# A change to a kernel

A Trainium2 kernel in Tile for eight cores. Each change is traced through the code before it is run; then its result is given, and at the end why.

## The inputs

From the reference program:

~~~python
D_MODEL = 1024
BATCH = 1
SEQ = 1024
DEPTH = 1
GRID_W = 64
CTX_LEN = 256
NA_HEADS = 8
NA_DH = 64
NA_W = NA_HEADS * NA_DH
NA_KH = 8
NA_KW = 16
GDN_HEADS = 4
GDN_DK = 128
GDN_DV = 128
GDN_W = GDN_HEADS * GDN_DV
GDN_QKV_W = 2 * GDN_HEADS * GDN_DK + GDN_W
GDN_CHUNK = 64
CONV_K = 5
ROPE_AXIS_DIM = GDN_DK // 2
ROPE_BASE = 10000.0
EPS = 1e-6
MIX_W = NA_W + GDN_W
IN_WIDTHS = (NA_W, NA_W, NA_W, NA_W, GDN_QKV_W, GDN_W, 2 * GDN_HEADS, 2 * GDN_HEADS)
IN_DIM = sum(IN_WIDTHS)
IN_SPLITS = tuple(int(s) for s in np.cumsum(IN_WIDTHS)[:-1])
kernel_name = 'hybrid_natten_gdn_diffusion_block'
_drawn_inputs = setup_float32
def setup_float32(seed: int = 0) -> dict:
    key = jax.random.key(0)
    ks = jax.random.split(key, 16)
    f32 = jnp.float32
    nrm = lambda kk, shape, s: jax.random.normal(kk, shape, f32) * s
    x = nrm(ks[0], (BATCH, SEQ, D_MODEL), 1.0)
    c = nrm(ks[1], (BATCH, D_MODEL), 1.0)
    ctx = nrm(ks[2], (BATCH, CTX_LEN, D_MODEL), 1.0)
    c_ctx = nrm(ks[3], (D_MODEL,), 1.0)
    w_ada = nrm(ks[4], (DEPTH, D_MODEL, 3 * D_MODEL), 0.5 * D_MODEL ** -0.5)
    b_ada = nrm(ks[5], (DEPTH, 3 * D_MODEL), 0.01)
    g_pre = 1.0 + nrm(ks[6], (DEPTH, D_MODEL), 0.02)
    g_post = 1.0 + nrm(ks[7], (DEPTH, D_MODEL), 0.02)
    w_in = nrm(ks[8], (DEPTH, D_MODEL, IN_DIM), D_MODEL ** -0.5)
    conv_w = nrm(ks[9], (DEPTH, CONV_K, GDN_QKV_W), CONV_K ** -0.5)
    rpb = nrm(ks[10], (DEPTH, NA_HEADS, 2 * NA_KH - 1, 2 * NA_KW - 1), 0.1)
    A_log = jnp.log(jax.random.uniform(ks[11], (DEPTH, 2, GDN_HEADS), f32, 1.0, 16.0))
    dt = jnp.exp(jax.random.uniform(ks[12], (DEPTH, 2, GDN_HEADS), f32,
                                    math.log(1e-3), math.log(1e-1)))
    dt_bias = dt + jnp.log(-jnp.expm1(-dt))
    gdn_norm_w = 1.0 + nrm(ks[13], (DEPTH, GDN_DV), 0.02)
    w_out = nrm(ks[14], (DEPTH, MIX_W, D_MODEL), MIX_W ** -0.5)
    return {'x': x, 'c': c, 'ctx': ctx, 'c_ctx': c_ctx, 'w_ada': w_ada, 'b_ada': b_ada,
            'g_pre': g_pre, 'g_post': g_post, 'w_in': w_in, 'conv_w': conv_w, 'rpb': rpb,
            'A_log': A_log, 'dt_bias': dt_bias, 'gdn_norm_w': gdn_norm_w, 'w_out': w_out}
def setup_float32(seed=0):
    import zlib
    import numpy as np
    out = dict(_drawn_inputs(seed))
    spreads = {}
    factors = {'b_ada': 4.821, 'g_pre': 6.551, 'g_post': 8.0, 'rpb': 8.0, 'gdn_norm_w': 8.0}
    for name, (base, spread) in spreads.items():
        noise = np.random.default_rng([zlib.crc32(name.encode()), seed]).standard_normal(out[name].shape)
        drawn = base * np.exp(spread * noise) if base else spread * noise
        out[name] = jnp.asarray(drawn.astype(out[name].dtype))
    for name, factor in factors.items():
        out[name] = (out[name] * factor).astype(out[name].dtype)
    return out
def setup_inputs():
    return {k: jnp.asarray(v).astype(jnp.bfloat16) for k, v in setup_float32(0).items()}
~~~

## The kernel

This version passes the check below. Parts that the changes do not touch are left out, as marked.

~~~python
import numpy as np
import ml_dtypes
from concourse import mybir
import concourse.bass as bass
from concourse.libnrt import get_dma_mask_from_physical, logical_to_physical_core_id
from concourse.kernels.custom_comms.mesh import (
    tile_mesh_allgather_device,
    tile_mesh_alltoall_device,
)
AF = mybir.ActivationFunctionType
ALU = mybir.AluOpType
AX = mybir.AxisListType
BF = mybir.dt.bfloat16
HF = mybir.dt.float16
F32 = mybir.dt.float32
NEG = -1.0e30
G8 = [list(range(8))]
KSET = [(0, 4), (0, 4), (0, 5), (1, 6), (2, 7), (3, 8), (4, 8), (4, 8)]
LEVELS = [1, 2, 4, 8, 16, 32, 64]
def input_shard_spec():
    a8 = ("core_a", "core_b", "hbm")
    return {"w_ada": (None, None, a8), "x": (None, a8, None), "ctx": (None, a8, None)}
def _bf(a):
    return np.ascontiguousarray(np.asarray(a, np.float32).astype(ml_dtypes.bfloat16))
def _hf(a):
    return np.ascontiguousarray(np.asarray(a, np.float32).astype(np.float16))
def _mkap(ap, dims):
    from concourse.ap import AP
    return AP(tensor=ap.tensor, offset=ap.offset, ap=dims)
def _peers(arm):
    base = arm.logical - arm.logical % 8
    def to(r):
        ph = logical_to_physical_core_id(base + r, arm.node_id_4)
        return ph % 8, get_dma_mask_from_physical(int(arm) % 128, ph)
    return arm.logical % 8, to
def _arrivals(arm):
    base = arm.logical - arm.logical % 8
    me = int(arm) % 128
    return sum(bin(get_dma_mask_from_physical(logical_to_physical_core_id(base + q, arm.node_id_4), me)).count("1") for q in range(8))
def _tables():
# ... lines 41 to 53 left out
    C = np.concatenate([np.cos(ar), np.cos(ar), np.cos(ac), np.cos(ac)], 1)
    S = np.concatenate([-np.sin(ar), np.sin(ar), -np.sin(ac), np.sin(ac)], 1)
# ... lines 56 to 61 left out
    tri = (j[:, None] <= j[None, :]).astype(np.float32)
    t["tri"] = tri
    sel = np.zeros((10, 10, 128), np.float32)
    for n in range(10):
        sel[n, n] = 16.0
# ... lines 67 to 87 left out
def kernel(tc, ins, outs):
    nc = tc.nc
    out = outs[0]
    T = _tables()
    D = {k: nc.inline_tensor(v, name="tb_" + k) for k, v in T.items()}
    sy = nc.sync
    from contextlib import ExitStack
    with ExitStack() as es:
# ... lines 96 to 98 left out
        dp = es.enter_context(tc.tile_pool(name="dp", bufs=1, space=bass.MemoryType.DRAM))
        tmp = es.enter_context(tc.sbuf_pool(name="tmp", bufs=1))
        def bank(dt=F32, name="b"):
            return ps.tile([128, 512 if dt == F32 else 1024], dt, name=name, tag="b")
        def t_(shape, dt=HF, name=None, tag=None):
            return sb.tile(shape, dt, name=name, tag=tag or name)
        aq = nc.scalar
        cb = t_([128, 384], BF, name="cb")
        sy.dma_start(out=cb[:], in_=D["cb"][:, :])
        identb, revb, negm = cb[:, 0:128], cb[:, 128:256], cb[:, 256:384]
# ... lines 109 to 115 left out
        sy.dma_start(out=wada[:], in_=ins["w_ada"][0].rearrange("(k p) n -> p k n", p=128))
        xt = t_([128, 1024], BF, name="xt")
        sy.dma_start(out=xt[:], in_=ins["x"][0])
        ct = t_([32, 1024], BF, name="ct")
        sy.dma_start(out=ct[:], in_=ins["ctx"][0])
        ch = t_([128, 704], name="ch")
        ident, rev = ch[:, 0:128], ch[:, 128:256]
        lmask = ch[:, 256:704].rearrange("p (l c) -> p l c", l=7)
        sy.dma_start(out=ch[:], in_=D["ch"][:, :])
        pid = sy.partition_id()
        dr = sy.snap(pid % 2)
        hd = sy.snap(pid // 2)
        pid_v = nc.vector.partition_id()
        dr_v = nc.vector.snap(pid_v % 2)
# ... lines 130 to 134 left out
        bcol = nc.vector.snap(dr_v * 4 + pid_v // 2)
        wv = ins["w_in"][0].rearrange("(k p) n -> p k n", p=128)
        wg = t_([128, 8, 3, 128], BF, name="wg")
        cwr = t_([15, 128], BF, name="cwr")
        gpr = t_([8, 128], BF, name="gpr")
        alog = t_([128, 2], BF, name="alog")
        def ldg(s):
            sy.dma_start(out=wg[:, :, s, :], in_=wv[:, :, bass.ds(hd * 128 + (2048 + 512 * s), 128)])
        sy.dma_start(out=alog[:, 0:1], in_=ins["A_log"][0].rearrange("d h -> (d h)")[bass.ds(dr * 4 + hd, 1)].partition_broadcast(128))
        sy.dma_start(out=alog[:, 1:2], in_=ins["dt_bias"][0].rearrange("d h -> (d h)")[bass.ds(dr * 4 + hd, 1)].partition_broadcast(128))
        ldg(1)
        for s in range(3):
            sy.dma_start(out=cwr[s * 5:(s + 1) * 5, :], in_=ins["conv_w"][0, :, bass.ds(hd * 128 + 512 * s, 128)])
        sy.dma_start(out=gpr[:], in_=ins["g_post"][0].rearrange("(k p) -> k p", p=128))
        ldg(0)
        ldg(2)
        perm = t_([128, 128], name="perm")
        sy.dma_start(out=perm[:], in_=D["perm"][bass.ds(dr, 1)].rearrange("o p n -> (o p) n"))
        dirf = t_([128, 130], F32, name="dirf")
        sy.dma_start(out=dirf[:], in_=D["dirf"][bass.ds(dr, 1)].rearrange("o p n -> (o p) n"))
        permf = dirf[:, 0:128]
# ... lines 156 to 163 left out
        ones_b = t_([128, 128], name="ones_b")
# ... lines 165 to 168 left out
        scr = dp.tile([1, 640], BF, name="scr")
        Brev = t_([128, 14, 64], BF, name="Brev")
        sel = t_([10, 1280], name="sel")
        nmask = t_([128, 12, 128], BF, name="nmask")
        def warm(n, rhs):
            wm = bank(F32, "wm")
            w = rhs.shape[-1]
            for _ in range(n):
                last = nc.tensor.matmul(wm[:, 0:w], identb, rhs, start=True, stop=True)
            return last
# ... lines 179 to 183 left out
        def pt_(shape, name, dt=F32):
            return sb.tile(shape, dt, name=name)
# ... lines 186 to 207 left out
        junk = tmp.tile([128, 1024], BF, name="junk", tag="junk", bufs=2)
        junk2 = tmp.tile([128, 1024], BF, name="junkb", tag="junk", bufs=2)
        nc.scalar.activation(out=junk[:, 0:512], in_=xt[:, 0:512], func=AF.Square, accum_out=ss[:, 0:1])
        nc.vector.scalar_tensor_tensor(out=junk2[:, 0:512], in0=xt[:, 512:1024], scalar=1.0, in1=xt[:, 512:1024],
                                       op0=ALU.mult, op1=ALU.mult, accum_out=ss[:, 1:2])
        cwp = bank(F32, "cwp")
        nc.tensor.matmul(cwp[:, 0:15], cwr[:], identb[0:15, 0:15], start=True, stop=True)
        gpp = bank(BF, "gpp")
        nc.tensor.transpose(gpp[:, 0:8], gpr[:], identb[0:8, 0:8])
        rsx = t_([128, 1], F32, name="rsx")
        rsc = t_([32, 1], F32, name="rsc")
        nc.scalar.activation(out=junk[0:32, 512:1024], in_=ct[:, 0:512], func=AF.Square, accum_out=ss[0:32, 2:3])
        nc.vector.scalar_tensor_tensor(out=junk2[0:32, 512:1024], in0=ct[:, 512:1024], scalar=1.0, in1=ct[:, 512:1024],
                                       op0=ALU.mult, op1=ALU.mult, accum_out=ss[0:32, 3:4])
# ... lines 222 to 229 left out
        pX = [ps2.tile([128, 1024], F32, name=f"pX{i}", tag="na") for i in range(2)]
        pC = bank(F32, "pC")
        def px_(k):
            return pX[k // 2 % 2][:, (k // 4 * 2 + k % 2) * 128:(k // 4 * 2 + k % 2) * 128 + 128]
# ... lines 234 to 238 left out
        madd = t_([128, 24, 2], F32, name="madd")
# ... lines 240 to 258 left out
        with tc.collective(replica_groups=G8, sems=5, stream="hT", shared_outs=[h[:] for h in hT] + [hTc[:]]) as cc:
# ... lines 260 to 267 left out
                cc.wait_inc(cc.sems[h], incs[h], acquire=[hT[h][:]])
            cc.wait_inc(cc.sems[4], incs[4], acquire=[hTc[:]])
        wqk = t_([128, 8, 128], BF, name="wqk")
        wtm = t_([128, 8, 208], BF, name="wtm")
        ropet = t_([128, 1024], name="ropet")
        tri = t_([128, 128], F32, name="tri")
        gnw = t_([128, 128], BF, name="gnw")
        wout = t_([128, 8, 1024], BF, name="wout")
        with tc.issue_after(trig.ins):
            for w_ in (wqk, wtm, ropet, tri, gnw, wout, nmask, sel):
                nc.gpsimd.memset(w_[(slice(0, 1),) + (slice(None),) + (slice(0, 1),) * (len(w_.shape) - 2)], 0.0)
            nc.gpsimd.dma_start(out=scr[:, :], in_=zpad[:])
        sy.dma_start(out=wtm[:, :, 0:64], in_=wv[:, :, bass.ds(pid * 64 + 1024, 64)])
        sy.dma_start(out=wtm[:, :, 80:144], in_=wv[:, :, bass.ds(pid * 64 + 1536, 64)])
        sy.dma_start(out=wtm[:, :, 144:208], in_=wv[:, :, bass.ds(pid * 64 + 3584, 64)])
        sy.dma_start(out=wtm[:, :, 64:80], in_=wv[:, :, 4096:4112])
        rope = ropet[:].rearrange("p (t a c) -> p t a c", t=2, a=4)
        sy.dma_start(out=ropet[:], in_=D["rope"][bass.ds(dr, 1)].rearrange("o p n -> (o p) n"))
        sy.dma_start(out=wqk[:, :, 0:64], in_=wv[:, :, bass.ds(pid * 64, 64)])
        sy.dma_start(out=wqk[:, :, 64:128], in_=wv[:, :, bass.ds(pid * 64 + 512, 64)])
        sy.dma_start(out=tri[:], in_=D["tri"][:, :])
        sy.dma_start(out=gnw[:], in_=ins["gdn_norm_w"][0].partition_broadcast(128))
        sy.dma_start(out=scr[0, 48:48 + 465], in_=ins["rpb"][0, bass.ds(pid, 1)].rearrange("o a b -> o (a b)"))
        sy.dma_start(out=sel[:], in_=D["sel"][:, :])
        sy.dma_start(out=nmask[:], in_=D["nmask"][:, :, :])
        for a2 in range(2):
            off = 48 + (-6 - (1 - a2) + 7) * 31 + (0 - 63 + 15)
            src = _mkap(scr[0, off:off + 1], [[1, 64], [31, 14], [1, 64]])
            sy.dma_start(out=Brev[a2 * 64:(a2 + 1) * 64, :, :], in_=src)
        sy.dma_start(out=wout[:], in_=ins["w_out"][0].rearrange("(k p) n -> p k n", p=128))
        wd = t_([128, 15, 128], name="wd")
        es2 = ExitStack()
        es2.enter_context(tc.issue_after(hsd.ins))
        cw = t_([128, 15], F32, name="cw")
        nc.vector.tensor_copy(out=cw[:], in_=cwp[:, 0:15])
        for a in (5, 6, 7, 8, 9, 0, 1, 2, 3, 4, 10, 11, 12, 13, 14):
            nc.vector.tensor_scalar(out=wd[:, a, :], in0=ident, scalar1=cw[:, a:a + 1], scalar2=None, op0=ALU.mult)
        al = pt_([128, 2], "al")
        nc.vector.tensor_copy(out=al[:], in_=alog[:])
        ggc = pt_([128, 8], "ggc")
        nc.vector.tensor_tensor(out=ggc[:], in0=gpp[:, 0:8], in1=madd[:, 16:24, 0], op=ALU.mult)
        gdg = t_([128, 8, 128], name="gdg")
        for k in range(8):
            nc.vector.tensor_scalar(out=gdg[:, k, :], in0=ident[:], scalar1=ggc[:, k:k + 1], scalar2=None, op0=ALU.mult)
        grow = t_([128, 1024], F32, name="grow")
        for h in range(2):
            pg = bank(F32, "pg")
            nc.tensor.matmul(pg[:, :], ones_b[:], gdg[:, 4 * h:4 * h + 4, :].rearrange("p a b -> p (a b)"), start=True, stop=True)
            nc.vector.tensor_copy(out=grow[:, h * 512:(h + 1) * 512], in_=pg[:, :])
        es2.close()
        eA = pt_([128, 1], "eA")
        nc.scalar.activation(out=eA[:], in_=al[:, 0:1], func=AF.Exp)
        sil = pt_([128, 1], "sil")
        nc.scalar.activation(out=sil[:], in_=eA[:], func=AF.Silu)
        Xm = [t_([128, 7, 5, 128], name=f"Xm{g}") for g in range(2)]
        Dm = [t_([128, 5, 128], name=f"Dm{g}") for g in range(2)]
        DT = [t_([128, 5, 128], name=f"DT{g}") for g in range(2)]
# ... lines 325 to 334 left out
        O = t_([128, 3, 4, 128], name="O")
        R = t_([128, 3, 4, 128], name="R")
        C = t_([128, 3, 2, 128], name="C")
        def chunk(s, n, d):
            if n < 2:
                v = C[:, s, bass.ds(d * (1 - 2 * n) + n, 1), :]
            else:
                a = (n - 2) % 4
                v = (O if n < 6 else R)[:, s, bass.ds(d * (3 - 2 * a) + a, 1), :]
            return v.rearrange("p a b -> p (a b)")
        def QN(n, d):
            return chunk(0, n, d)
        ec = [0]
        def evac(out, in_):
            if ec[0] % 2 == 0:
                nc.scalar.copy(out=out, in_=in_)
            else:
                nc.vector.tensor_copy(out=out, in_=in_)
            ec[0] += 1
        def hx(k, lo, n):
            return hT[k // 2][:, lo:lo + n, k % 2, :]
        def proj_own():
            pj = {s: bank(F32, f"pj{s}") for s in (1, 0, 2)}
            for k in range(8):
                for s in (1, 0, 2):
                    nc.tensor.matmul(pj[s][:].rearrange("p (a b) -> p a b", b=128), wg[:, k, s, :], hT[k // 2][:, bass.ds(dr_t * 4, 4), k % 2, :], start=k == 0, stop=k == 7)
            for s in (1, 0, 2):
                evac(rawx[:, s, 2:514], pj[s][:])
        def proj_c(s, dst):
            pj = bank(F32, "pj")
            for k in range(8):
                nc.tensor.matmul(pj[:, 0:256], wg[:, k, s, :], hc[:, k, :], start=k == 0, stop=k == 7)
            evac(dst, pj[:, 0:256])
        def conv(s, ctx):
            pc = bank(F32, "pc")
            raw, dst, ln = (rawc, C, 2) if ctx else (rawx, O, 4)
            for a in range(ln):
                for tap in range(5):
                    nc.tensor.matmul(pc[:, a * 128:(a + 1) * 128], raw[:, s, a * 128 + tap:a * 128 + tap + 128], wd[:, s * 5 + tap, :], start=tap == 0, stop=tap == 4)
            nc.scalar.activation(out=dst[:, s], in_=pc[:, 0:ln * 128].rearrange("p (a b) -> p a b", b=128), func=AF.Silu)
        zs = t_([128, 8, 128], name="zs")
        ba = t_([128, 10, 16], F32, name="ba")
        tokl = [None]
        def tokproj(n):
            pz = bank(F32, "pz")
            w = 80 if n < 2 else 208
            pzv = pz[:, 0:2 * w].rearrange("p (a c) -> p a c", a=2)
            for a in range(2):
                for k in range(8):
                    h = hc[:, k, a * 128:(a + 1) * 128] if n < 2 else hT[k // 2][:, n + a - 2, k % 2, :]
                    tokl[0] = nc.tensor.matmul(pz[:, a * w:(a + 1) * w], h, wtm[:, k, 0:w], start=k == 0, stop=k == 7)
            if n >= 2:
                nc.scalar.activation(out=zs[:, n - 2:n, :], in_=pzv[:, :, 80:208], func=AF.Silu)
            for a in range(2):
                t, last, o = (a, 1, 0) if n < 2 else (n + a - 2, 7, 2)
                nc.vector.tensor_copy(out=ba[:, bass.ds(dr_v * (last - 2 * t) + (t + o), 1), :], in_=pzv[:, a:a + 1, 64:80])
            nc.vector.tensor_copy(out=Vaug[:, n:n + 2, :], in_=pzv[:, :, 0:64])
        sk = t_([128, 3, 4], F32, name="sk")
        def sumsq(src, dst, n, mul):
            for a in range(n):
                jk = tmp.tile([128, 128], HF, name="jk", tag="jk", bufs=2)
                nc.scalar.activation(out=jk[:], in_=src[:, a, :], func=AF.Square, accum_out=dst[:, a:a + 1])
            nc.vector.tensor_scalar(out=dst[:, 0:n], in0=dst[:, 0:n], scalar1=mul, scalar2=mul * 1e-6, op0=ALU.mult, op1=ALU.add)
            nc.gpsimd.tensor_tensor(out=dst[:, 0:n], in0=dst[:, 0:n], in1=nhalf[:, 0:n], op=ALU.pow)
        def l2n(src, dst, n):
            for a in range(n):
                nc.vector.tensor_scalar(out=src[:, a, :], in0=src[:, a, :], scalar1=dst[:, a:a + 1], scalar2=None, op0=ALU.mult)
        def do_rope(xv):
            r1_ = tmp.tile([128, 4, 128], HF, name="r1_", tag="r1_", bufs=2)
            r2_ = tmp.tile([128, 4, 128], HF, name="r2_", tag="r2_", bufs=2)
            nc.vector.tensor_tensor(out=r1_[:], in0=xv, in1=rope[:, 0, :, :], op=ALU.mult)
            xw = xv.rearrange("p a (x h d) -> p (a x) h d", x=2, h=2)
            sw = rope[:, 1, :, :].rearrange("p a (x h d) -> p (a x) h d", x=2, h=2)
            rw = r2_[:].rearrange("p a (x h d) -> p (a x) h d", x=2, h=2)
            for h in range(2):
                nc.vector.tensor_tensor(out=rw[:, :, h, :], in0=xw[:, :, 1 - h, :], in1=sw[:, :, h, :], op=ALU.mult)
            nc.vector.tensor_tensor(out=xv, in0=r1_[:], in1=r2_[:], op=ALU.add)
        qa = t_([64, 1024], name="qa")
        ka = t_([64, 1280], name="ka")
        def na_proj(g):
            n = 512 if g < 2 else 256
            pj = bank(F32, "pj")
            for k in range(8):
                if g < 2:
                    nc.tensor.matmul(pj[:].rearrange("p (a b) -> p a b", b=128), wqk[:, k, :], hx(k, 4 * g, 4), start=k == 0, stop=k == 7)
                else:
                    nc.tensor.matmul(pj[:, 0:256], wqk[:, k, :], hc[:, k, :], start=k == 0, stop=k == 7)
            if g < 2:
                nc.scalar.mul(out=qa[:, g * 512:g * 512 + n], in_=pj[0:64, 0:n], mul=0.125)
            nc.vector.tensor_copy(out=ka[:, g * 512:g * 512 + n], in_=pj[64:128, 0:n])
# ... lines 425 to 432 left out
        nc.vector.tensor_scalar(out=rawx[:, :, 0:2], in0=phv[:, :, 0:2], scalar1=dirf[:, 128:129], scalar2=None, op0=ALU.mult)
        nc.vector.tensor_scalar(out=rawx[:, :, 514:516], in0=phv[:, :, 2:4], scalar1=dirf[:, 129:130], scalar2=None, op0=ALU.mult)
        hc = t_([128, 8, 256], name="hc")
        nc.vector.tensor_copy(out=hc[:].rearrange("p k (s c) -> p s k c", c=32), in_=hTc[:])
        conv(1, False)
        conv(0, False)
        conv(2, False)
        proj_c(1, rawc[:, 1, 2:258])
        proj_c(2, rawc[:, 2, 2:258])
        sumsq(O[:, 1], sk[:, 1], 4, 1.0)
        sumsq(O[:, 0], sk[:, 0], 4, 128.0)
        do_rope(O[:, 1])
        do_rope(O[:, 0])
        conv(1, True)
        conv(2, True)
        l2n(O[:, 1], sk[:, 1], 4)
        l2n(O[:, 0], sk[:, 0], 4)
        with tc.collective(replica_groups=G8, sems=1, stream="pair", shared_outs=[R[:]]) as cc:
            for arm in tc.SwitchCoreId([mybir.EngineType.Pool], n=512):
                r, to = _peers(arm)
                pp, mm = to(r ^ 1)
                cc.remote_dma(R[:], O[:], remote_sem=cc.sems[0], pid=pp, routing_id=arm.pa.rid, dma_engine_mask=mm)
                cc.wait_inc(cc.sems[0], bin(mm).count("1"), acquire=[R[:]])
        for n in range(0, 10, 2):
            tokproj(n)
        Bq = t_([128, 12, 128], BF, name="Bq")
        Brv = Brev[:].rearrange("p (d b) c -> p d (b c)", b=2)
        for (lo, hi, src0) in ((0, 4, 0), (4, 7, 4), (7, 11, 1), (11, 12, 5)):
            pb = bank(F32, "pb")
            n = (hi - lo) * 128
            with tc.issue_after(tokl[0].ins):
                nc.tensor.matmul(pb[:, 0:n], revb, Brv[:, src0:src0 + hi - lo, :].rearrange("p a b -> p (a b)"), start=True, stop=False)
            nc.tensor.matmul(pb[:, 0:n], identb, nmask[:, lo:hi, :].rearrange("p a b -> p (a b)"), start=False, stop=True)
            nc.scalar.copy(out=Bq[:, lo:hi, :], in_=pb[:, 0:n].rearrange("p (a b) -> p a b", b=128))
        sumsq(C[:, 1], sk[:, 2], 2, 1.0)
        l2n(C[:, 1], sk[:, 2], 2)
        kqT = t_([128, 10, 2, 128], name="kqT")
        kp = t_([128, 10, 128], name="kp")
        vp = t_([128, 10, 128], name="vp")
        def pqpp(lo):
            pq = bank(F32, "pq")
            w = 2 if lo else 1
            for n in (lo, lo + 1):
                c = (n - lo) * w * 128
                nc.tensor.matmul(pq[:, c:c + 128], chunk(1, n, dr_t), perm[:], start=True, stop=True)
                if lo:
                    nc.tensor.matmul(pq[:, c + 128:c + 256], chunk(0, n, dr_t), perm[:], start=True, stop=True)
            evac(kqT[:, lo:lo + 2, 0:w, :], pq[:, 0:w * 256].rearrange("p (a w b) -> p a w b", a=2, w=w))
            pp_ = bank(F32, "pp")
            for n in (lo, lo + 1):
                nc.tensor.matmul(pp_[:, (n - lo) * 128:(n - lo + 1) * 128], perm[:], chunk(1, n, dr_t), start=True, stop=True)
                nc.tensor.matmul(pp_[:, (n - lo + 2) * 128:(n - lo + 3) * 128], perm[:], chunk(2, n, dr_t), start=True, stop=True)
            nc.vector.tensor_copy(out=kp[:, lo:lo + 2, :], in_=pp_[:, 0:256].rearrange("p (a b) -> p a b", b=128))
            nc.scalar.copy(out=vp[:, lo:lo + 2, :], in_=pp_[:, 256:512].rearrange("p (a b) -> p a b", b=128))
        AQ = t_([128, 10, 2, 128], name="AQ")
        dec = t_([128, 10, 128], name="dec", tag="xx0")
        def mk_AQ(n):
            pk = bank(F32, "pkk")
            w = 2 if n >= 2 else 1
            nc.tensor.matmul(pk[:, 0:w * 128], kqT[:, n, 0, :], kqT[:, n, 0:w, :].rearrange("p a b -> p (a b)"), start=True, stop=True)
            nc.vector.scalar_tensor_tensor(out=AQ[:, n, 0:w, :], in0=pk[:, 0:w * 128].rearrange("p (a b) -> p a b", b=128), scalar=beta[:, n:n + 1],
                                           in1=dec[:, n:n + 1, :].to_broadcast([128, w, 128]), op0=ALU.mult, op1=ALU.mult)
# ... lines 495 to 497 left out
        qd = t_([128, 10, 128], name="qd", tag="xx7")
# ... lines 499 to 504 left out
        def na_geo(i):
            j0, j1 = KSET[i]
            nk = j1 - j0
            b0 = (j0 - i + 3) if i in (0, 1, 6, 7) else 7 + (j0 - i + 2)
            return j0, nk, b0, nk * 128 + 256
        Ps, PTs = {}, {}
        def na_S(i):
            j0, nk, b0, W = na_geo(i)
            pS = ps2.tile([128, 1024], F32, name="pSc", tag="na")
            qi = qa[:, i * 128:(i + 1) * 128]
            nc.tensor.matmul(pS[:, 0:512], identb, Bq[:, b0:b0 + 4, :].rearrange("p a b -> p (a b)"), start=True, stop=False)
            nc.tensor.matmul(pS[:, 0:512], qi, ka[:, j0 * 128:j0 * 128 + 512], start=False, stop=True)
            if nk == 5:
                nc.tensor.matmul(pS[:, 512:640], qi, ka[:, j0 * 128 + 512:j0 * 128 + 640], start=True, stop=False)
                nc.tensor.matmul(pS[:, 512:640], identb, Bq[:, b0 + 4, :], start=False, stop=True)
            nc.tensor.matmul(pS[:, nk * 128:W], qi, ka[:, 1024:1280], start=True, stop=True)
            nc.vector.tensor_reduce(out=nm[:, i:i + 1], in_=pS[:, 0:W], axis=AX.X, op=ALU.max, negate=True)
            P = tmp.tile([128, 896], HF, name="P", tag="P", bufs=2)
            nc.scalar.activation(out=P[:, 0:W], in_=pS[:, 0:W], func=AF.Exp, bias=nm[:, i:i + 1], accum_out=sums[:, i:i + 1])
            Ps[i] = P
        def na_T(i):
            j0, nk, b0, W = na_geo(i)
            pT = bank(HF, "pTt")
            for a in range(nk + 2):
                nc.tensor.transpose(pT[:, a * 128:(a + 1) * 128], Ps[i][:, a * 128:(a + 1) * 128], ident)
            PT = tmp.tile([128, 896], HF, name="PT", tag="PT", bufs=2)
            if i % 2:
                nc.vector.tensor_copy(out=PT[:, 0:W], in_=pT[:, 0:W])
            else:
                nc.scalar.copy(out=PT[:, 0:W], in_=pT[:, 0:W])
            PTs[i] = PT
        def na_O(i):
            j0, nk, b0, W = na_geo(i)
            PT = PTs[i]
            pO = bank(F32, "pO")
            vch = [j0 + a + 2 for a in range(nk)] + [0, 1]
            for a, vc in enumerate(vch):
                nc.tensor.matmul(pO[:, 0:64], PT[:, a * 128:(a + 1) * 128], Vaug[:, vc, :], start=a == 0, stop=a == nk + 1)
            nc.vector.reciprocal(out=rcp[:, i:i + 1], in_=sums[:, i:i + 1])
            nc.vector.scalar_tensor_tensor(out=ani[:, i:i + 1, 0:64], in0=pO[:, 0:64].unsqueeze(1), scalar=rcp[:, i:i + 1], in1=zs[:, i:i + 1, 0:64], op0=ALU.mult, op1=ALU.mult)
        def half(ap, b, par):
            return ap.rearrange("p (n t b) -> p t n b", t=2, b=b)[:, par]
        def halves(ap, b, par):
            return ap.rearrange("p a (n t b) -> p t (a n) b", t=2, b=b)[:, par]
        def inv_X(l, b, g):
            px = bank(F32, "px")
            for a in range(5):
                nc.tensor.matmul(px[:, a * 64:(a + 1) * 64].rearrange("p (n b) -> p n b", b=b), AQ[:, g * 5 + a, 0, :], half(Dm[g][:, a, :], b, 0), start=True, stop=True)
            nc.vector.tensor_tensor(out=halves(Xm[g][:, l], b, 0), in0=px[:, 0:320].rearrange("p (n b) -> p n b", b=b),
                                    in1=lm5[:, l].rearrange("p a (n b) -> p (a n) b", b=b), op=ALU.mult)
# ... lines 555 to 569 left out
        ZT = t_([128, 10, 128], name="ZT", tag="rawx")
        Mt = t_([128, 10, 128], name="Mt", tag="wada")
        QT = t_([128, 10, 128], name="QT")
        def v5(p, lo, hi):
            return p[:, lo * 128:hi * 128].rearrange("p (a b) -> p a b", b=128)
        def yz1(g):
            lo, hi = g * 5, g * 5 + 5
            p1 = ps2.tile([128, 1024], F32, name="p1", tag="na")
            for n in range(lo, hi):
                nc.tensor.matmul(p1[:, (n - lo) * 128:(n - lo + 1) * 128], Dm[g][:, n - lo, :], bkd[:, n, :], start=True, stop=True)
            nc.scalar.copy(out=Yt[:, lo:hi, :], in_=v5(p1, 0, 5))
            lx = max(lo, 2)
            p3 = ps2.tile([128, 1024], F32, name="p3", tag="na")
            for n in range(lx, hi):
                nc.tensor.matmul(p3[:, (n - lo) * 128:(n - lo + 1) * 128], Dm[g][:, n - lo, :], qkT[:, n, :], start=True, stop=True)
            nc.vector.tensor_copy(out=ZT[:, lx:hi, :], in_=v5(p3, lx - lo, 5))
        def yz2(g):
            lo, hi = g * 5, g * 5 + 5
            lx = max(lo, 2)
            p2 = ps2.tile([128, 1024], F32, name="p2", tag="na")
            for n in range(lo, hi):
                nc.tensor.matmul(p2[:, (n - lo) * 128:(n - lo + 1) * 128], nkg[:, n, :], Yt[:, n, :], start=True, stop=True)
            nc.scalar.copy(out=Mt[:, lo:hi, :], in_=v5(p2, 0, 5))
            p4 = ps2.tile([128, 1024], F32, name="p4", tag="na")
            for n in range(lx, hi):
                o = p4[:, (n - lo) * 128:(n - lo + 1) * 128]
                nc.tensor.matmul(o, nkg[:, n, :], ZT[:, n, :], start=True, stop=False)
                nc.tensor.matmul(o, qd[:, n, :], perm[:], start=False, stop=True)
            nc.vector.tensor_copy(out=QT[:, lx:hi, :], in_=v5(p4, lx - lo, 5))
        St = [t_([128, 128], name=f"St{n}") for n in range(10)]
        def scan(n):
            if n < 9:
                pS = bank(F32, "pS")
                nc.tensor.matmul(pS[:, 0:128], Yt[:, n, :], vp[:, n, :], start=True, stop=n == 0)
                if n:
                    nc.tensor.matmul(pS[:, 0:128], Mt[:, n, :], St[n][:], start=False, stop=True)
                    nc.vector.scalar_tensor_tensor(out=St[n + 1][:], in0=St[n][:], scalar=gl[:, n:n + 1], in1=pS[:, 0:128], op0=ALU.mult, op1=ALU.add)
                else:
                    nc.vector.tensor_copy(out=St[n + 1][:], in_=pS[:, 0:128])
            if n >= 2:
                po = bank(F32, "po")
                nc.tensor.matmul(po[:, 0:128], ZT[:, n, :], vp[:, n, :], start=True, stop=False)
                nc.tensor.matmul(po[:, 0:128], QT[:, n, :], St[n][:], start=False, stop=True)
                nc.scalar.copy(out=agi[:, bass.ds(dr_a * (7 - 2 * (n - 2)) + n - 2, 1), :], in_=po[:, 0:128].unsqueeze(1))
        na_proj(0)
        bsel = pt_([128, 20], "bsel")
        nc.vector.tensor_copy(out=bsel[:, 0:10].unsqueeze(2), in_=ba[:, :, bass.ds(bcol, 1)])
        nc.vector.tensor_copy(out=bsel[:, 10:20].unsqueeze(2), in_=ba[:, :, bass.ds(bcol + 8, 1)])
        gps = bank(F32, "gps")
        nc.tensor.matmul(gps[:, 0:20], permf, bsel[:], start=True, stop=True)
        beta = pt_([128, 10], "beta")
        nc.scalar.activation(out=beta[:], in_=gps[:, 0:10], func=AF.Tanh, scale=0.5)
        nc.vector.tensor_scalar(out=beta[:], in0=beta[:], scalar1=0.5, scalar2=0.5, op0=ALU.mult, op1=ALU.add)
        sp = pt_([128, 10], "sp")
        nc.scalar.activation(out=sp[:], in_=gps[:, 10:20], func=AF.Softplus, bias=al[:, 1:2])
        na_proj(1)
        na_proj(2)
        gg = pt_([128, 10], "gg")
        nc.vector.tensor_scalar(out=gg[:], in0=sp[:], scalar1=eA[:, 0:1], scalar2=-1.0, op0=ALU.mult, op1=ALU.mult)
        pqpp(0)
        pqpp(2)
        gp = bank(F32, "gp")
        nc.tensor.matmul(gp[0:10, 32:160], gg[:], tri[:], start=True, stop=True)
        nc.tensor.matmul(gp[:, 0:10], tri[:], gg[:], start=True, stop=True)
        nc.tensor.matmul(gp[:, 16:26], ones_f[:], gg[:], start=True, stop=True)
        hl = t_([10, 2, 128], name="hl")
# ... lines 636 to 642 left out
        nc.scalar.activation(out=gl[:], in_=gp[:, 16:26], func=AF.Exp)
        ek = pt_([128, 10], "ek")
        nc.vector.tensor_tensor(out=ek[:], in0=gp[:, 16:26], in1=ngc[:], op=ALU.add)
        nc.scalar.activation(out=ek[:], in_=ek[:], func=AF.Exp)
        na_S(0)
        pqpp(4)
        kk2 = pt_([128, 10], "kk2")
        nc.vector.tensor_tensor(out=kk2[:], in0=ek[:], in1=beta[:], op=ALU.mult)
        kk3 = pt_([128, 10], "kk3")
        nc.vector.tensor_scalar(out=kk3[:], in0=eg[:], scalar1=-1.0, scalar2=None, op0=ALU.mult)
        def mk_dec(lo, hi):
            pd = bank(F32, "pd")
            for n in range(lo, hi):
                o = pd[:, (n - lo) * 128:(n - lo + 1) * 128]
                nc.tensor.matmul(o, sel[:, n * 128:(n + 1) * 128], hl[:, 0, :], start=True, stop=False)
                nc.tensor.matmul(o, sel[:, n * 128:(n + 1) * 128], hl[:, 1, :], start=False, stop=False)
                nc.tensor.matmul(o, identb, negm, start=False, stop=True)
            for n in range(lo, hi):
                nc.scalar.activation(out=dec[:, n, :], in_=pd[:, (n - lo) * 128:(n - lo + 1) * 128], func=AF.Exp, bias=ngc[:, n:n + 1])
        mk_dec(0, 3)
        pqpp(6)
        mk_dec(3, 6)
        pqpp(8)
        egp = bank(F32, "egp")
        nc.tensor.matmul(egp[:, 0:10], permf, eg[:], start=True, stop=True)
        egn = pt_([128, 10], "egn")
        nc.vector.tensor_copy(out=egn[:], in_=egp[:, 0:10])
        for n in range(10):
            nc.gpsimd.tensor_scalar(out=bkd[:, n, :], in0=kp[:, n, :], scalar1=kk2[:, n:n + 1], scalar2=None, op0=ALU.mult)
            nc.gpsimd.tensor_scalar(out=nkg[:, n, :], in0=kp[:, n, :], scalar1=kk3[:, n:n + 1], scalar2=None, op0=ALU.mult)
        for n in range(5):
            mk_AQ(n)
        na_S(1)
        na_T(0)
        mk_dec(6, 8)
        mk_dec(8, 10)
        na_O(0)
        for n in range(5, 10):
            mk_AQ(n)
        for n in range(2, 10):
            nc.vector.tensor_scalar(out=qd[:, n, :], in0=QN(n, dr_v), scalar1=egn[:, n:n + 1], scalar2=None, op0=ALU.mult)
        fill = {0: (lambda: na_S(2), lambda: (na_T(1), na_O(1))),
                1: (lambda: na_S(3), lambda: (na_T(2), na_O(2))),
                2: (lambda: na_S(4), lambda: (na_T(3), na_O(3))),
                3: (lambda: na_S(5), lambda: (na_T(4), na_O(4))),
                4: (lambda: na_S(6), lambda: (na_T(5), na_O(5))),
                5: (lambda: na_S(7), lambda: (na_T(6), na_O(6))),
                6: (lambda: None, lambda: (na_T(7), na_O(7))),
                7: (lambda: yz1(0), lambda: None),
                8: (lambda: yz2(0), lambda: (scan(0), scan(1)))}
        for t in range(9):
            if t < 7:
                inv_X(t, LEVELS[t], 0)
# ... lines 696 to 715 left out
        py = [ps2.tile([128, 1024], F32, name=f"py{i}", tag="na") for i in range(2)]
        def out_na(h, m):
            nc.tensor.matmul(py[h][:, 0:512], mixT[:, m, :], wout[:, m, h * 512:(h + 1) * 512], start=m == 0, stop=False)
# ... lines 719 to 753 left out
        def gate(i):
            nc.vector.tensor_tensor(out=mg[i][:], in0=po[i][:, 0:256].rearrange("p (a b) -> p a b", b=128), in1=gz[:, 2 * i:2 * i + 2, :], op=ALU.mult)
        gate(1)
        for i in range(2):
            for h in range(2):
                jk = tmp.tile([128, 128], HF, name="jko", tag="jk", bufs=2)
# ... lines 760 to 778 left out
        for h in range(2):
            junk = tmp.tile([128, 1024], BF, name="junk3", tag="junk", bufs=2)
# ... lines 781 to 787 left out
        NP = 4
        resb = [t_([128, 1024 // NP], BF, name=f"resb{c}") for c in range(NP)]
        fin = [t_([128, 8, 1024 // NP], BF, name=f"fin{c}", tag=f"hT{c}") for c in range(NP)]
        for c in range(NP):
            cs = slice(c * (1024 // NP), (c + 1) * (1024 // NP))
            res = tmp.tile([128, 1024 // NP], HF, name="res", tag="res", bufs=1)
# ... lines 794 to 808 left out
~~~

## The check

Each version is built for the chip and then run in the instruction-level simulator with its race detector on. The run must end, and the outputs must be finite and agree with the reference within bounds. A version can fail by a data race, a semaphore race, a deadlock, NaN or inf, wrong values, a read of memory that it has not written, or a refusal by the build. The simulator fills memory that was never written with NaN and refuses most reads of bytes that still belong to an earlier tile. Tile gives a tile its slot at its first write; tiles of one tag take their slots in the order in which the code first writes them, while other ready work may be reordered; a deadlock over slots is found when the kernel is built.

## Change 1, to the kernel above

~~~diff
--- before.py
+++ after.py
@@ -140,14 +140,19 @@
         alog = t_([128, 2], BF, name="alog")
         def ldg(s):
             sy.dma_start(out=wg[:, :, s, :], in_=wv[:, :, bass.ds(hd * 128 + (2048 + 512 * s), 128)])
-        sy.dma_start(out=alog[:, 0:1], in_=ins["A_log"][0].rearrange("d h -> (d h)")[bass.ds(dr * 4 + hd, 1)].partition_broadcast(128))
-        sy.dma_start(out=alog[:, 1:2], in_=ins["dt_bias"][0].rearrange("d h -> (d h)")[bass.ds(dr * 4 + hd, 1)].partition_broadcast(128))
         ldg(1)
+        ldg(0)
+        ldg(2)
+        wtm = t_([128, 8, 208], BF, name="wtm")
+        sy.dma_start(out=wtm[:, :, 0:64], in_=wv[:, :, bass.ds(pid * 64 + 1024, 64)])
+        sy.dma_start(out=wtm[:, :, 80:144], in_=wv[:, :, bass.ds(pid * 64 + 1536, 64)])
+        sy.dma_start(out=wtm[:, :, 144:208], in_=wv[:, :, bass.ds(pid * 64 + 3584, 64)])
+        sy.dma_start(out=wtm[:, :, 64:80], in_=wv[:, :, 4096:4112])
         for s in range(3):
             sy.dma_start(out=cwr[s * 5:(s + 1) * 5, :], in_=ins["conv_w"][0, :, bass.ds(hd * 128 + 512 * s, 128)])
         sy.dma_start(out=gpr[:], in_=ins["g_post"][0].rearrange("(k p) -> k p", p=128))
-        ldg(0)
-        ldg(2)
+        sy.dma_start(out=alog[:, 0:1], in_=ins["A_log"][0].rearrange("d h -> (d h)")[bass.ds(dr * 4 + hd, 1)].partition_broadcast(128))
+        sy.dma_start(out=alog[:, 1:2], in_=ins["dt_bias"][0].rearrange("d h -> (d h)")[bass.ds(dr * 4 + hd, 1)].partition_broadcast(128))
         perm = t_([128, 128], name="perm")
         sy.dma_start(out=perm[:], in_=D["perm"][bass.ds(dr, 1)].rearrange("o p n -> (o p) n"))
         dirf = t_([128, 130], F32, name="dirf")
@@ -210,10 +215,6 @@
         nc.scalar.activation(out=junk[:, 0:512], in_=xt[:, 0:512], func=AF.Square, accum_out=ss[:, 0:1])
         nc.vector.scalar_tensor_tensor(out=junk2[:, 0:512], in0=xt[:, 512:1024], scalar=1.0, in1=xt[:, 512:1024],
                                        op0=ALU.mult, op1=ALU.mult, accum_out=ss[:, 1:2])
-        cwp = bank(F32, "cwp")
-        nc.tensor.matmul(cwp[:, 0:15], cwr[:], identb[0:15, 0:15], start=True, stop=True)
-        gpp = bank(BF, "gpp")
-        nc.tensor.transpose(gpp[:, 0:8], gpr[:], identb[0:8, 0:8])
         rsx = t_([128, 1], F32, name="rsx")
         rsc = t_([32, 1], F32, name="rsc")
         nc.scalar.activation(out=junk[0:32, 512:1024], in_=ct[:, 0:512], func=AF.Square, accum_out=ss[0:32, 2:3])
@@ -268,19 +269,14 @@
                 cc.wait_inc(cc.sems[h], incs[h], acquire=[hT[h][:]])
             cc.wait_inc(cc.sems[4], incs[4], acquire=[hTc[:]])
         wqk = t_([128, 8, 128], BF, name="wqk")
-        wtm = t_([128, 8, 208], BF, name="wtm")
         ropet = t_([128, 1024], name="ropet")
         tri = t_([128, 128], F32, name="tri")
         gnw = t_([128, 128], BF, name="gnw")
         wout = t_([128, 8, 1024], BF, name="wout")
         with tc.issue_after(trig.ins):
-            for w_ in (wqk, wtm, ropet, tri, gnw, wout, nmask, sel):
+            for w_ in (wqk, ropet, tri, gnw, wout, nmask, sel):
                 nc.gpsimd.memset(w_[(slice(0, 1),) + (slice(None),) + (slice(0, 1),) * (len(w_.shape) - 2)], 0.0)
             nc.gpsimd.dma_start(out=scr[:, :], in_=zpad[:])
-        sy.dma_start(out=wtm[:, :, 0:64], in_=wv[:, :, bass.ds(pid * 64 + 1024, 64)])
-        sy.dma_start(out=wtm[:, :, 80:144], in_=wv[:, :, bass.ds(pid * 64 + 1536, 64)])
-        sy.dma_start(out=wtm[:, :, 144:208], in_=wv[:, :, bass.ds(pid * 64 + 3584, 64)])
-        sy.dma_start(out=wtm[:, :, 64:80], in_=wv[:, :, 4096:4112])
         rope = ropet[:].rearrange("p (t a c) -> p t a c", t=2, a=4)
         sy.dma_start(out=ropet[:], in_=D["rope"][bass.ds(dr, 1)].rearrange("o p n -> (o p) n"))
         sy.dma_start(out=wqk[:, :, 0:64], in_=wv[:, :, bass.ds(pid * 64, 64)])
@@ -295,6 +291,10 @@
             src = _mkap(scr[0, off:off + 1], [[1, 64], [31, 14], [1, 64]])
             sy.dma_start(out=Brev[a2 * 64:(a2 + 1) * 64, :, :], in_=src)
         sy.dma_start(out=wout[:], in_=ins["w_out"][0].rearrange("(k p) n -> p k n", p=128))
+        cwp = bank(F32, "cwp")
+        nc.tensor.matmul(cwp[:, 0:15], cwr[:], identb[0:15, 0:15], start=True, stop=True)
+        gpp = bank(BF, "gpp")
+        nc.tensor.transpose(gpp[:, 0:8], gpr[:], identb[0:8, 0:8])
         wd = t_([128, 15, 128], name="wd")
         es2 = ExitStack()
         es2.enter_context(tc.issue_after(hsd.ins))
@@ -304,16 +304,6 @@
             nc.vector.tensor_scalar(out=wd[:, a, :], in0=ident, scalar1=cw[:, a:a + 1], scalar2=None, op0=ALU.mult)
         al = pt_([128, 2], "al")
         nc.vector.tensor_copy(out=al[:], in_=alog[:])
-        ggc = pt_([128, 8], "ggc")
-        nc.vector.tensor_tensor(out=ggc[:], in0=gpp[:, 0:8], in1=madd[:, 16:24, 0], op=ALU.mult)
-        gdg = t_([128, 8, 128], name="gdg")
-        for k in range(8):
-            nc.vector.tensor_scalar(out=gdg[:, k, :], in0=ident[:], scalar1=ggc[:, k:k + 1], scalar2=None, op0=ALU.mult)
-        grow = t_([128, 1024], F32, name="grow")
-        for h in range(2):
-            pg = bank(F32, "pg")
-            nc.tensor.matmul(pg[:, :], ones_b[:], gdg[:, 4 * h:4 * h + 4, :].rearrange("p a b -> p (a b)"), start=True, stop=True)
-            nc.vector.tensor_copy(out=grow[:, h * 512:(h + 1) * 512], in_=pg[:, :])
         es2.close()
         eA = pt_([128, 1], "eA")
         nc.scalar.activation(out=eA[:], in_=al[:, 0:1], func=AF.Exp)
@@ -374,7 +364,6 @@
             nc.scalar.activation(out=dst[:, s], in_=pc[:, 0:ln * 128].rearrange("p (a b) -> p a b", b=128), func=AF.Silu)
         zs = t_([128, 8, 128], name="zs")
         ba = t_([128, 10, 16], F32, name="ba")
-        tokl = [None]
         def tokproj(n):
             pz = bank(F32, "pz")
             w = 80 if n < 2 else 208
@@ -382,7 +371,7 @@
             for a in range(2):
                 for k in range(8):
                     h = hc[:, k, a * 128:(a + 1) * 128] if n < 2 else hT[k // 2][:, n + a - 2, k % 2, :]
-                    tokl[0] = nc.tensor.matmul(pz[:, a * w:(a + 1) * w], h, wtm[:, k, 0:w], start=k == 0, stop=k == 7)
+                    nc.tensor.matmul(pz[:, a * w:(a + 1) * w], h, wtm[:, k, 0:w], start=k == 0, stop=k == 7)
             if n >= 2:
                 nc.scalar.activation(out=zs[:, n - 2:n, :], in_=pzv[:, :, 80:208], func=AF.Silu)
             for a in range(2):
@@ -411,12 +400,13 @@
             nc.vector.tensor_tensor(out=xv, in0=r1_[:], in1=r2_[:], op=ALU.add)
         qa = t_([64, 1024], name="qa")
         ka = t_([64, 1280], name="ka")
+        napl = [None]
         def na_proj(g):
             n = 512 if g < 2 else 256
             pj = bank(F32, "pj")
             for k in range(8):
                 if g < 2:
-                    nc.tensor.matmul(pj[:].rearrange("p (a b) -> p a b", b=128), wqk[:, k, :], hx(k, 4 * g, 4), start=k == 0, stop=k == 7)
+                    napl[0] = nc.tensor.matmul(pj[:].rearrange("p (a b) -> p a b", b=128), wqk[:, k, :], hx(k, 4 * g, 4), start=k == 0, stop=k == 7)
                 else:
                     nc.tensor.matmul(pj[:, 0:256], wqk[:, k, :], hc[:, k, :], start=k == 0, stop=k == 7)
             if g < 2:
@@ -434,18 +424,33 @@
         nc.vector.tensor_scalar(out=rawx[:, :, 514:516], in0=phv[:, :, 2:4], scalar1=dirf[:, 129:130], scalar2=None, op0=ALU.mult)
         hc = t_([128, 8, 256], name="hc")
         nc.vector.tensor_copy(out=hc[:].rearrange("p k (s c) -> p s k c", c=32), in_=hTc[:])
+        for n in range(2, 10, 2):
+            tokproj(n)
+        tokproj(0)
+        bsel = pt_([128, 20], "bsel")
+        nc.vector.tensor_copy(out=bsel[:, 0:10].unsqueeze(2), in_=ba[:, :, bass.ds(bcol, 1)])
+        nc.vector.tensor_copy(out=bsel[:, 10:20].unsqueeze(2), in_=ba[:, :, bass.ds(bcol + 8, 1)])
         conv(1, False)
         conv(0, False)
+        sumsq(O[:, 1], sk[:, 1], 4, 1.0)
+        do_rope(O[:, 1])
         conv(2, False)
+        sumsq(O[:, 0], sk[:, 0], 4, 128.0)
+        do_rope(O[:, 0])
+        l2n(O[:, 1], sk[:, 1], 4)
         proj_c(1, rawc[:, 1, 2:258])
         proj_c(2, rawc[:, 2, 2:258])
-        sumsq(O[:, 1], sk[:, 1], 4, 1.0)
-        sumsq(O[:, 0], sk[:, 0], 4, 128.0)
-        do_rope(O[:, 1])
-        do_rope(O[:, 0])
+        gps = bank(F32, "gps")
+        nc.tensor.matmul(gps[:, 0:20], permf, bsel[:], start=True, stop=True)
+        beta = pt_([128, 10], "beta")
+        nc.scalar.activation(out=beta[:], in_=gps[:, 0:10], func=AF.Tanh, scale=0.5)
+        nc.vector.tensor_scalar(out=beta[:], in0=beta[:], scalar1=0.5, scalar2=0.5, op0=ALU.mult, op1=ALU.add)
         conv(1, True)
         conv(2, True)
-        l2n(O[:, 1], sk[:, 1], 4)
+        sp = pt_([128, 10], "sp")
+        nc.scalar.activation(out=sp[:], in_=gps[:, 10:20], func=AF.Softplus, bias=al[:, 1:2])
+        gg = pt_([128, 10], "gg")
+        nc.vector.tensor_scalar(out=gg[:], in0=sp[:], scalar1=eA[:, 0:1], scalar2=-1.0, op0=ALU.mult, op1=ALU.mult)
         l2n(O[:, 0], sk[:, 0], 4)
         with tc.collective(replica_groups=G8, sems=1, stream="pair", shared_outs=[R[:]]) as cc:
             for arm in tc.SwitchCoreId([mybir.EngineType.Pool], n=512):
@@ -453,19 +458,28 @@
                 pp, mm = to(r ^ 1)
                 cc.remote_dma(R[:], O[:], remote_sem=cc.sems[0], pid=pp, routing_id=arm.pa.rid, dma_engine_mask=mm)
                 cc.wait_inc(cc.sems[0], bin(mm).count("1"), acquire=[R[:]])
-        for n in range(0, 10, 2):
-            tokproj(n)
+        sumsq(C[:, 1], sk[:, 2], 2, 1.0)
+        l2n(C[:, 1], sk[:, 2], 2)
+        na_proj(0)
         Bq = t_([128, 12, 128], BF, name="Bq")
         Brv = Brev[:].rearrange("p (d b) c -> p d (b c)", b=2)
         for (lo, hi, src0) in ((0, 4, 0), (4, 7, 4), (7, 11, 1), (11, 12, 5)):
             pb = bank(F32, "pb")
             n = (hi - lo) * 128
-            with tc.issue_after(tokl[0].ins):
+            with tc.issue_after(napl[0].ins):
                 nc.tensor.matmul(pb[:, 0:n], revb, Brv[:, src0:src0 + hi - lo, :].rearrange("p a b -> p (a b)"), start=True, stop=False)
             nc.tensor.matmul(pb[:, 0:n], identb, nmask[:, lo:hi, :].rearrange("p a b -> p (a b)"), start=False, stop=True)
             nc.scalar.copy(out=Bq[:, lo:hi, :], in_=pb[:, 0:n].rearrange("p (a b) -> p a b", b=128))
-        sumsq(C[:, 1], sk[:, 2], 2, 1.0)
-        l2n(C[:, 1], sk[:, 2], 2)
+        ggc = pt_([128, 8], "ggc")
+        nc.vector.tensor_tensor(out=ggc[:], in0=gpp[:, 0:8], in1=madd[:, 16:24, 0], op=ALU.mult)
+        gdg = t_([128, 8, 128], name="gdg")
+        for k in range(8):
+            nc.vector.tensor_scalar(out=gdg[:, k, :], in0=ident[:], scalar1=ggc[:, k:k + 1], scalar2=None, op0=ALU.mult)
+        grow = t_([128, 1024], F32, name="grow")
+        for h in range(2):
+            pg = bank(F32, "pg")
+            nc.tensor.matmul(pg[:, :], ones_b[:], gdg[:, 4 * h:4 * h + 4, :].rearrange("p a b -> p (a b)"), start=True, stop=True)
+            nc.vector.tensor_copy(out=grow[:, h * 512:(h + 1) * 512], in_=pg[:, :])
         kqT = t_([128, 10, 2, 128], name="kqT")
         kp = t_([128, 10, 128], name="kp")
         vp = t_([128, 10, 128], name="vp")
@@ -611,23 +625,6 @@
                 nc.tensor.matmul(po[:, 0:128], ZT[:, n, :], vp[:, n, :], start=True, stop=False)
                 nc.tensor.matmul(po[:, 0:128], QT[:, n, :], St[n][:], start=False, stop=True)
                 nc.scalar.copy(out=agi[:, bass.ds(dr_a * (7 - 2 * (n - 2)) + n - 2, 1), :], in_=po[:, 0:128].unsqueeze(1))
-        na_proj(0)
-        bsel = pt_([128, 20], "bsel")
-        nc.vector.tensor_copy(out=bsel[:, 0:10].unsqueeze(2), in_=ba[:, :, bass.ds(bcol, 1)])
-        nc.vector.tensor_copy(out=bsel[:, 10:20].unsqueeze(2), in_=ba[:, :, bass.ds(bcol + 8, 1)])
-        gps = bank(F32, "gps")
-        nc.tensor.matmul(gps[:, 0:20], permf, bsel[:], start=True, stop=True)
-        beta = pt_([128, 10], "beta")
-        nc.scalar.activation(out=beta[:], in_=gps[:, 0:10], func=AF.Tanh, scale=0.5)
-        nc.vector.tensor_scalar(out=beta[:], in0=beta[:], scalar1=0.5, scalar2=0.5, op0=ALU.mult, op1=ALU.add)
-        sp = pt_([128, 10], "sp")
-        nc.scalar.activation(out=sp[:], in_=gps[:, 10:20], func=AF.Softplus, bias=al[:, 1:2])
-        na_proj(1)
-        na_proj(2)
-        gg = pt_([128, 10], "gg")
-        nc.vector.tensor_scalar(out=gg[:], in0=sp[:], scalar1=eA[:, 0:1], scalar2=-1.0, op0=ALU.mult, op1=ALU.mult)
-        pqpp(0)
-        pqpp(2)
         gp = bank(F32, "gp")
         nc.tensor.matmul(gp[0:10, 32:160], gg[:], tri[:], start=True, stop=True)
         nc.tensor.matmul(gp[:, 0:10], tri[:], gg[:], start=True, stop=True)
@@ -644,8 +641,6 @@
         ek = pt_([128, 10], "ek")
         nc.vector.tensor_tensor(out=ek[:], in0=gp[:, 16:26], in1=ngc[:], op=ALU.add)
         nc.scalar.activation(out=ek[:], in_=ek[:], func=AF.Exp)
-        na_S(0)
-        pqpp(4)
         kk2 = pt_([128, 10], "kk2")
         nc.vector.tensor_tensor(out=kk2[:], in0=ek[:], in1=beta[:], op=ALU.mult)
         kk3 = pt_([128, 10], "kk3")
@@ -659,10 +654,13 @@
                 nc.tensor.matmul(o, identb, negm, start=False, stop=True)
             for n in range(lo, hi):
                 nc.scalar.activation(out=dec[:, n, :], in_=pd[:, (n - lo) * 128:(n - lo + 1) * 128], func=AF.Exp, bias=ngc[:, n:n + 1])
+        na_proj(1)
+        pqpp(0)
         mk_dec(0, 3)
-        pqpp(6)
+        na_proj(2)
+        pqpp(2)
         mk_dec(3, 6)
-        pqpp(8)
+        pqpp(4)
         egp = bank(F32, "egp")
         nc.tensor.matmul(egp[:, 0:10], permf, eg[:], start=True, stop=True)
         egn = pt_([128, 10], "egn")
@@ -672,24 +670,28 @@
             nc.gpsimd.tensor_scalar(out=nkg[:, n, :], in0=kp[:, n, :], scalar1=kk3[:, n:n + 1], scalar2=None, op0=ALU.mult)
         for n in range(5):
             mk_AQ(n)
-        na_S(1)
-        na_T(0)
-        mk_dec(6, 8)
-        mk_dec(8, 10)
-        na_O(0)
-        for n in range(5, 10):
-            mk_AQ(n)
-        for n in range(2, 10):
-            nc.vector.tensor_scalar(out=qd[:, n, :], in0=QN(n, dr_v), scalar1=egn[:, n:n + 1], scalar2=None, op0=ALU.mult)
-        fill = {0: (lambda: na_S(2), lambda: (na_T(1), na_O(1))),
-                1: (lambda: na_S(3), lambda: (na_T(2), na_O(2))),
-                2: (lambda: na_S(4), lambda: (na_T(3), na_O(3))),
-                3: (lambda: na_S(5), lambda: (na_T(4), na_O(4))),
-                4: (lambda: na_S(6), lambda: (na_T(5), na_O(5))),
-                5: (lambda: na_S(7), lambda: (na_T(6), na_O(6))),
-                6: (lambda: None, lambda: (na_T(7), na_O(7))),
-                7: (lambda: yz1(0), lambda: None),
-                8: (lambda: yz2(0), lambda: (scan(0), scan(1)))}
+        def second_a():
+            pqpp(6)
+            mk_dec(6, 8)
+            for n in range(5, 7):
+                mk_AQ(n)
+        def second_b():
+            pqpp(8)
+            mk_dec(8, 10)
+            for n in range(7, 10):
+                mk_AQ(n)
+        def mk_qd():
+            for n in range(2, 10):
+                nc.vector.tensor_scalar(out=qd[:, n, :], in0=QN(n, dr_v), scalar1=egn[:, n:n + 1], scalar2=None, op0=ALU.mult)
+        fill = {0: (second_a, lambda: na_S(0)),
+                1: (second_b, lambda: (na_S(1), na_T(0), na_O(0))),
+                2: (lambda: na_S(2), lambda: (na_T(1), na_O(1))),
+                3: (lambda: na_S(3), lambda: (na_T(2), na_O(2))),
+                4: (lambda: na_S(4), lambda: (na_T(3), na_O(3))),
+                5: (lambda: na_S(5), lambda: (na_T(4), na_O(4), mk_qd())),
+                6: (lambda: na_S(6), lambda: (na_T(5), na_O(5))),
+                7: (lambda: yz1(0), lambda: (na_S(7), na_T(6), na_O(6))),
+                8: (lambda: yz2(0), lambda: (scan(0), scan(1), na_T(7), na_O(7)))}
         for t in range(9):
             if t < 7:
                 inv_X(t, LEVELS[t], 0)
~~~

### Trace

1. The hunks, in the diff's order.
 - Loads: `alog` moves later; `ldg(0)`, `ldg(2)` and the four `wtm` loads move earlier on the `sy` queue. `wtm` is now created there.
 - `cwp` and `gpp` (two tiles of tag "b", with a matmul and a transpose) move to after the `wout` load.
 - `wtm` leaves the `memset` tuple; its old creation and loads go.
 - `ggc`, `gdg`, `grow` and the two `pg` banks move to after the `Bq` loop.
 - `tokl` goes; `napl` appears in `na_proj` and anchors the `Bq` matmuls.
 - `tokproj(2,4,6,8,0)`, `bsel`, `gps`, `beta`, `sp`, `gg` move before the pair collective; `sumsq`/`do_rope`/`l2n` are interleaved with `conv`.
 - `na_proj(0)` moves before `Bq`; `na_proj(1)`, `na_proj(2)` go between the `mk_dec` and `pqpp` calls.
 - `pqpp(6)`, `pqpp(8)`, `mk_dec(6, 8)`, `mk_dec(8, 10)` and `mk_AQ(5..9)` go into `second_a` and `second_b`, run from `fill`; the `qd` loop becomes `mk_qd`; the attention steps shift by two trips.

2. Loads. `wtm[:, :, 0:64]`, `80:144`, `144:208` and `64:80` together cover 208 columns. `pid` and `wv` exist before the new place (`pid = sy.partition_id()` and `wv = ins["w_in"]...`). The removed memset touched one partition under `issue_after(trig.ins)` and only delayed the loads. The loads write every byte that `wtm[:, k, 0:w]` reads, so nothing loses its writer. `alog` is still loaded before `al` copies it.

3. `cwp` and `gpp`. Could `gpp` held longer choke tag "b"? The pool depth is in a line left out. `gpp` is written before `proj_own`, which holds three `pj` tiles, and is freed by the `ggc` multiply. That multiply needs only `gpp` and `madd`, neither of which waits for a later "b" tile, so as ready work it can free the slot. `cwp` is freed by the `cw` copy, which reads only `cwp` and stands under `issue_after(hsd.ins)`, behind the earlier `hsd`. No cycle shows in the printed lines.

4. `tokproj` early. The trips n=2,4,6,8 read `hT[k // 2][:, n + a - 2, ...]`, indices 0 to 7; n=0 reads `hc`, whose copy from `hTc` stands directly above. With dr=0, `ba` rows are t+2 = 2..9 and t = 0,1. With dr=1, n=2,a=0 gives 7+0+2=9, and n=8,a=1 gives -7+7+2=2; the n=0 pair gives 1 and 0. All ten rows exist before `bsel` reads `ba`. Closed.

5. `gps`, `beta`, `sp`, `gg`. `gps` stays live from its matmul to the Softplus, with two context `conv` banks between. The Softplus reads `gps` and `al` and does not need the `conv` results, so it cannot be part of a slot cycle. `eA` is computed above, right after `es2.close()`. `beta` is written before `mk_AQ` and `kk2`. Closed.

6. `rawc`, `O` and the collective. `proj_c(1)` and `proj_c(2)` precede `conv(1, True)` and `conv(2, True)`. `sumsq(O[:, 1])` follows `conv(1, False)`, and `sumsq(O[:, 0])` follows `conv(0, False)`. Both `l2n` calls and `conv(2, False)` come before `cc.remote_dma(R[:], O[:]...)`, so `O` is final in program order when it is sent.

7. `napl`. `na_proj(0)` runs before the `Bq` loop and sets `napl[0]` at k=7 with g=0, so `napl[0].ins` is a matmul, not None. `ggc` and `grow` still stand before the omitted tail. Closed.

8. The chunk pipeline. The calls now run `pqpp(0)`, `mk_dec(0, 3)`, `pqpp(2)`, `mk_dec(3, 6)`, `pqpp(4)`. `pqpp(lo)` writes `kp[:, lo:lo + 2, :]`, so after these three calls `kp` rows 0 to 5 are written. Rows 6,7 come from `pqpp(6)` in `second_a`, rows 8,9 from `pqpp(8)` in `second_b`.
 `mk_AQ(0..4)` needs `kqT` and `dec` rows 0..4: present. `mk_AQ(5,6)` follows `pqpp(6)` and `mk_dec(6, 8)`; `mk_AQ(7..9)` follows `pqpp(8)` and `mk_dec(8, 10)`. Those are ordered.

9. Who else reads `kp`? Between `egn` and `for n in range(5): mk_AQ(n)` stands an unchanged loop: `for n in range(10):` with `nc.gpsimd.tensor_scalar(out=bkd[:, n, :], in0=kp[:, n, :], ...)` and the same for `nkg`. The hunk shows its last line as context, and both sides of the diff skip the same three lines above it, so its range is still 10.
 Trip n=0 reads row 0, from `pqpp(0)`: written. Trip n=5 reads row 5, from `pqpp(4)`: written. Trip n=6 reads `kp[:, 6, :]`. Its writer, `pqpp(6)`, is called only in `second_a`, which `fill[0]` holds and which can run only once the `for t in range(9)` loop has begun, later in program order. Trips 7, 8 and 9 read rows 7, 8 and 9, equally early.

10. Could scheduling repair that? Dependencies are recorded from the order in which instructions are traced. A read traced before the write makes the write wait for the read, not the reverse. So `pqpp(6)`'s copy into `kp[:, 6:8, :]` comes after the GpSimd reads. Could earlier bytes serve instead? `kp = t_([128, 10, 128], name="kp")` has its own tag "kp", and no other printed tile uses it. Nothing printed writes rows 6 to 9 before, and `pqpp` is the only printed writer. In the version before, `pqpp(6)` and `pqpp(8)` stood above this loop, which is how all ten rows were filled there.

11. Consequence: GpSimd reads four chunks × 128 fp16 columns × 128 partitions of never-written SBUF. `bkd` and `nkg` rows 6..9 take NaN from the fill. Nothing printed recomputes them, and `yz1`/`yz2` feed them to `Yt`, `Mt` and `QT`, so the fault would also spread as NaN.

12. Remaining places. `mk_qd` runs at t=5, before `yz2(0)` at t=8 reads `qd`. `P` and `PT` hold two slots each: at t=1 `na_S(1)` precedes `na_T(0)`, so `Ps[0]` and `Ps[1]` fill the two. At t=8 `na_T(7)` reads `Ps[7]` from t=7. In `fill[7]`, the `yz1(0)` tiles and `pSc` share tag "na"; each is drained by its own copy or reduce. The tail of the t loop is left out, so when `ani` is sent on cannot be seen.

13. Weighing: loads, banks, `tokproj` and the collective close on printed lines. The one fault is the range-10 loop reading `kp` rows 6 to 9 ahead of `pqpp(6)` and `pqpp(8)`; it is certain on every schedule, since no edge can put the write first. The read itself is met before any NaN reaches an output, so the forecast is a read of memory that was never written, with NaN as its follow-on.

Verdict before the run: it reads memory that it has not written, or goes out of bounds (chance of passing: 3 in 100).

### Result

The version read memory that it had not written, or went out of bounds.

~~~text
concourse.bass_interp.WorkerFailure: Worker process crashed during simulation: 1 (exit code 1), 2 (exit code 1), 3 (exit code 1), 4 (exit code 1), 5 (exit code 1), 6 (exit code 1), 7 (exit code 1), 8 (exit code 1)
Worker 1 raised RuntimeError: Attempt to read data for sbuf tensor kp_1830 (id: 105) accessed memory that's uninitialized
(The other workers' errors are in this exception's `raised`, and on stderr.)
~~~

## Trying a fix

Step 9 found this fault: the message's sbuf tensor `kp_1830` is `kp`, whose rows 6 to 9 the `for n in range(10)` loop for `bkd` and `nkg` reads before `pqpp(6)` and `pqpp(8)`. All eight workers stop there. Each row pair needs its scaling after its own `pqpp`.

~~~diff
--- before.py
+++ after.py
@@ -666,11 +666,14 @@
         egn = pt_([128, 10], "egn")
         nc.vector.tensor_copy(out=egn[:], in_=egp[:, 0:10])
-        for n in range(10):
-            nc.gpsimd.tensor_scalar(out=bkd[:, n, :], in0=kp[:, n, :], scalar1=kk2[:, n:n + 1], scalar2=None, op0=ALU.mult)
-            nc.gpsimd.tensor_scalar(out=nkg[:, n, :], in0=kp[:, n, :], scalar1=kk3[:, n:n + 1], scalar2=None, op0=ALU.mult)
+        def mk_kg(lo, hi):
+            for n in range(lo, hi):
+                nc.gpsimd.tensor_scalar(out=bkd[:, n, :], in0=kp[:, n, :], scalar1=kk2[:, n:n + 1], scalar2=None, op0=ALU.mult)
+                nc.gpsimd.tensor_scalar(out=nkg[:, n, :], in0=kp[:, n, :], scalar1=kk3[:, n:n + 1], scalar2=None, op0=ALU.mult)
+        mk_kg(0, 6)
         for n in range(5):
             mk_AQ(n)
         def second_a():
             pqpp(6)
+            mk_kg(6, 8)
             mk_dec(6, 8)
             for n in range(5, 7):
@@ -678,4 +681,5 @@
         def second_b():
             pqpp(8)
+            mk_kg(8, 10)
             mk_dec(8, 10)
             for n in range(7, 10):
~~~

`mk_kg(0, 6)` reads only rows that `pqpp(0)`, `pqpp(2)` and `pqpp(4)` wrote; the other two calls directly follow their writers. All ten rows of `bkd` and `nkg` are still written once, and `yz1(0)` needs only rows 0 to 4. No tile or bank is added. The remaining risk is a fault the first one hid: the tail of the t loop is left out, and it may read `ani` before `na_O(7)`, now at t=8, or rows of `AQ` too early. A pass is likelier than not. Chance of passing: 75 in 100.

The patched version passed the check.

The run confirms that the `kp` read was the fault: with each scaling call behind its `pqpp`, the check passes. The patch cures it and gives up no part of the change; no printed place needs the same mending. "All eight workers stop there" claims more than is printed: all eight crashed, but the `kp` error is shown for worker 1. None of the three `mk_kg` calls was tested alone, and the patched version was not run on a chip.

## Why change 1 failed

In straight-line code, an instruction can consume only what writers traced before it have written, since dependencies follow trace order and a later write is made to wait for the read. The rule comes from the code's trace order and the simulator's refusal. In the original kernel all five `pqpp` calls stood above the scaling loop, and that protected its full range.

A chip would be harmed too: the GpSimd instructions would multiply whatever bytes SBUF held, and the printed code never recomputes those `bkd` and `nkg` rows (not run).

The trace in hindsight. The forecast was right, for the right cause; steps 9 and 10 decided it and hold. One remark in step 12 is false, without effect on the forecast: `pSc` is not drained by its reduce, since the Exp activation in `na_S` reads `pS[:, 0:W]` after it and is the last reader. That activation needs no later tile of tag "na", so no slot cycle follows.

The patched version keeps the rest of the change, so the doubts over tag "b" (pool depth left out, step 3) and the tail of the t loop (left out, step 12) ended without a failure in the simulator. Step 11's spread to NaN was not run, since the read was refused first.

To carry over. When a producer such as `pqpp` is split and part of it is deferred into later callbacks, list every reader of its tile, unchanged full-range loops included, and compare each loop's range with the rows written by that point.
